# A change to a kernel

A Trainium2 kernel in raw Bass. Each change is traced through the code before it is run; then its result is given, and at the end why.

## The inputs

From the reference program:

~~~python
D_MODEL = 1024
BATCH = 1
SEQ = 1024
DEPTH = 1
CTX_LEN = 256
GRID_W = 64
D_MIX = D_MODEL
D_CONV = D_MIX // 2
D_RWKV = D_MIX - D_CONV
RWKV_HEAD = 64
RWKV_HEADS = D_RWKV // RWKV_HEAD
W_LORA = 64
A_LORA = 64
G_LORA = 128
N_DIR = 2
D_FF = ((8 * D_MODEL // 3 + 127) // 128) * 128
PROJ = 3 * D_CONV + 3 * D_RWKV + W_LORA + A_LORA + G_LORA
RMS_EPS = 1e-6
GN_EPS = 64e-5
DECAY_SCALE = math.exp(-0.5)
HEAD_DIM = 64
FOX_HEADS = 8
SB_HEADS = 4
POOL_GROUPS = 4
POOL_WINDOWS = (2, 4, 8, 16)
POOL_GROUP_DIM = 64
FOX_W = FOX_HEADS * HEAD_DIM
SB_W = SB_HEADS * HEAD_DIM
POOL_W = POOL_GROUPS * POOL_GROUP_DIM
D_MIX_2 = FOX_W + POOL_W + SB_W
Q_BLOCK = 128
EPS = 1e-6
NEG = -1e30
IN_SPLITS = (
    FOX_W, FOX_W, FOX_W, FOX_W,
    FOX_HEADS,
    POOL_W, POOL_W,
    SB_W, SB_W, SB_W, SB_W,
)
D_IN = sum(IN_SPLITS)
_drawn_inputs = setup_inputs
def setup_inputs(seed=0):
    out = dict(first_inputs(seed))
    for name, value in second_inputs(seed + 1).items():
        if name != "x":
            out[name + "_2"] = value
    return out
def setup_inputs(seed=0):
    import zlib
    import numpy as np
    out = dict(_drawn_inputs(seed))
    spreads = {}
    factors = {'ctx': 8.0,
     'c_ctx': 8.0,
     'ada_b': 3.484,
     'rw_w0': 2.736,
     'rw_w_up': 7.157,
     'rw_k_k': 8.0,
     'rw_k_a': 7.414,
     'rw_ln_g': 4.995,
     'rw_ln_b': 8.0,
     'ffn_conv_b': 8.0,
     'norm_g_2': 5.069,
     'q_norm_g_2': 8.0,
     'k_norm_g_2': 8.0,
     'pool_scale_2': 8.0}
    for name, (base, spread) in spreads.items():
        noise = np.random.default_rng([zlib.crc32(name.encode()), seed]).standard_normal(out[name].shape)
        drawn = base * np.exp(spread * noise) if base else spread * noise
        out[name] = __import__('jax').numpy.asarray(drawn.astype(out[name].dtype))
    for name, factor in factors.items():
        out[name] = (out[name] * factor).astype(out[name].dtype)
    return out
~~~

## The kernel

This version passes the check below. Parts that the changes do not touch are left out, as marked.

~~~python
import numpy as np
import concourse.bass as bass
import concourse.mybir as mybir
from contextlib import ExitStack
F32 = mybir.dt.float32
F32R = mybir.dt.float32r
BF16 = mybir.dt.bfloat16
ALU = mybir.AluOpType
ACT = mybir.ActivationFunctionType
P = 128
D = 1024
KD = D // P
SEQ, CTX = 1024, 256
# ... lines 14 to 17 left out
NFF = 22
GRID_W = 64
GRID_H = SEQ // GRID_W
C = 64
# ... lines 22 to 26 left out
BANK = 512
# ... lines 28 to 65 left out
def product(nc, out, w_hi, w_lo, x_hi, x_lo, nk, cols):
    for k in range(nk):
        for n, (w, x) in enumerate(((w_hi, x_hi), (w_hi, x_lo), (w_lo, x_hi))):
            last = nc.tensor.matmul(out, w[:, k, :], x[:, k, cols], start=(k == 0 and n == 0),
                                    stop=(k == nk - 1 and n == 2))
    return last
def projections(nc, d, t):
# ... lines 73 to 79 left out
    MODS, MOD_SLOTS = 32, 4
# ... lines 81 to 107 left out
    before = {name: old for name, old, _ in TILES}
# ... lines 109 to 116 left out
    with ExitStack() as st:
        sem = Sems(nc, st, "b_")
        sb = lambda n, s, dt=F32: st.enter_context(nc.sbuf_tensor("b_" + n, s, dt))
        raw = t["raw_in"]
        with nc.sbuf_tensor("b_ada_in", [P, SLOTS_ADA, NADA], F32) as ada_in:
# ... lines 122 to 126 left out
        gain = sb("gain", [P, 2, KD])
        acc = sb("acc", [P, MOD_SLOTS])
# ... lines 129 to 143 left out
        ps = [st.enter_context(nc.psum_tensor(f"b_ps{n}", [P, BANK], F32)) for n in range(8)]
# ... lines 145 to 150 left out
        h_hi, h_lo = t["h_hi"], t["h_lo"]
# ... lines 152 to 155 left out
        cols = lambda g: slice(GROUPS[g][0], GROUPS[g][0] + GROUPS[g][1])
# ... lines 157 to 170 left out
                sp.wait_ge(sem("made"), job(m, j))
# ... lines 172 to 210 left out
            sp.wait_ge(sem("h_lo"), 3)
# ... lines 212 to 258 left out
                                         pre[x][i][quarter(h, b), :, C // 2 * b:C // 2 * (b + 1)]).then_inc(sem("pb"), 16)
            store_job(m, 5)
            store_conv(m)
            sp.wait_ge(sem("pb"), 256)
# ... lines 263 to 296 left out
                    pe.wait_ge(sem("h_lo"), g + 1)
# ... lines 298 to 430 left out
                act.wait_ge(sem("raw"), 16 * (i + 1))
# ... lines 432 to 452 left out
                        act.wait_ge(sem("made"), job(m, 2 * g + 1))
# ... lines 454 to 475 left out
                    act.wait_ge(sem("made"), job(m, j - 2))
# ... lines 477 to 489 left out
                    act.wait_ge(sem("h_lo"), 3)
# ... lines 491 to 495 left out
                act.wait_ge(sem("gain"), 1)
# ... lines 497 to 501 left out
                a.then_inc(sem("h_hi"), 1)
# ... lines 503 to 616 left out
        def _(pool):
            TT, TS = nc.gpsimd.tensor_tensor, nc.gpsimd.tensor_scalar
# ... lines 619 to 635 left out
                pool.wait_ge(sem("h_hi"), g + 1)
# ... lines 637 to 674 left out
        def _(dve):
            TT, TS, STT = nc.vector.tensor_tensor, nc.vector.tensor_scalar, nc.vector.scalar_tensor_tensor
# ... lines 677 to 716 left out
                TT(ops[:, s, 3, 0:n], kd[:, s, 0:n], pinv[:, s, 0:n], ALU.mult).then_inc(sem("made"), 1)
# ... lines 718 to 720 left out
                    dve.wait_ge(sem("made"), job(n - 1, 2 * g + 1))
# ... lines 722 to 786 left out
                a.then_inc(sem("gain"), 1)
                dve.wait_ge(sem("gain"), 1)
# ... lines 789 to 796 left out
                dve.wait_ge(sem("h_hi"), g + 1)
                dve.wait_ge(sem("full"), g + 1)
                TT(h_lo[:, k0:KD, cols(g)], xin[:, k0:KD, cols(g)], h_hi[:, k0:KD, cols(g)].bitcast(F32),
                   ALU.subtract).then_inc(sem("h_lo"), 1)
# ... lines 801 to 816 left out
            dve.wait_ge(sem("h_hi"), 3)
# ... lines 818 to 883 left out
def scan(nc, d, t):
    DIRS, HEADS = range(2), range(2)
    ROWS = [slice(HEAD * h, HEAD * h + HEAD) for h in HEADS]
    BATCH = 4
# ... lines 888 to 890 left out
    with ExitStack() as st:
        sem = Sems(nc, st, "c_")
        sb = lambda n, s, dt=F32: st.enter_context(nc.sbuf_tensor("c_" + n, s, dt))
# ... lines 894 to 912 left out
        raw = ring("raw", [P, 2, PAIRS, C], 2)
# ... lines 914 to 949 left out
                done = sem(f"w1_raw{n}") if n < 3 else t["ahead"](f"w1_{n}")
# ... lines 951 to 975 left out
                sp.dma_start(nb[:, 0:HB * HB], d["pb"][T].rearrange("x h b n r c -> (x h b n) (r c)")).then_inc(sem("nb"), 16)
# ... lines 977 to 1037 left out
        def _(pe):
            def heads(out, *pairs):
                for q in range(PAIRS):
                    for n, (still, moving) in enumerate(pairs):
                        for rows in ROWS:
                            last = nc.tensor.matmul(out[rows, q], still[rows, q], moving[rows, q],
# ... lines 1044 to 1200 left out
        def _(dve):
            TT, TS, STT = nc.vector.tensor_tensor, nc.vector.tensor_scalar, nc.vector.scalar_tensor_tensor
# ... lines 1203 to 1205 left out
            def chain_y(x, s):
                wait("p_y", x, s + 1 - NCTX)
                wait("yo", 1 - x, 2 * MET - 1 - s - NCTX + 1)
                part = y[:, :, tokens(x, s)]
# ... lines 1210 to 1224 left out
            def tiles(buf, m, row, col):
                n, size = HB // (2 * m), 2 * m * (HB + 1)
                start = row * HB + col
                part = buf[:, 0:n * size].rearrange("p (b z) -> p b z", z=size)
# ... lines 1229 to 1237 left out
            def dots(out, left, right, negate):
# ... lines 1239 to 1242 left out
                for j in range(m):
                    last = TT(cube(term(j)), bc(left[:, :, :, j], 3, m), bc(right[:, :, j], 2, m), ALU.mult)
# ... lines 1245 to 1299 left out
            for s in range(STEPS):
# ... lines 1301 to 1308 left out
                T, part = (s + 6) // BATCH, (s + 6) % BATCH
# ... lines 1310 to 1312 left out
        def _(pool):
# ... lines 1314 to 1318 left out
            for k in range(KD // 2):
# ... lines 1320 to 1322 left out
                nc.gpsimd.tensor_tensor(hc[:, k, 1], hc[:, k, 1].bitcast(F32), hc[:, k, 0].bitcast(F32), ALU.subtract).then_inc(sem("hc_lo"), 1)
            for n in range(3):
# ... lines 1325 to 1327 left out
                nc.gpsimd.tensor_tensor(w1_lo[:, n], w1_raw[:, n % 2], w1_hi[:, n].bitcast(F32), ALU.subtract).then_inc(sem("w1_lo"), 1)
def mix_up(nc, d, t):
    G = range(2)
    CONV = KD // 2
    PLAIN = 2
    ROWS = GRID_H // 2
    cols = lambda g: slice(BANK * g, BANK * (g + 1))
    UP_FIRST = [(0, 0), (1, 0), (0, 1), (1, 1)]
    with ExitStack() as st:
        sem = Sems(nc, st, "e_")
        sb = lambda n, s, dt=F32: st.enter_context(nc.sbuf_tensor("e_" + n, s, dt))
        hc, h2, x1, y = t["hc"], t["h2"], t["x"], t["y"]
# ... lines 1340 to 1342 left out
        with ExitStack() as early:
            at_first = lambda n, s: early.enter_context(nc.sbuf_tensor("e_" + n, s, F32))[:]
# ... lines 1345 to 1347 left out
            g_up, sg = at_first("g_up", [P, CH]), at_first("sg", [P, SEQ])
        raw = sb("raw_up", [P, 2, KD, P])
        main_hi, main_lo = sb("main_hi", [P, 4, CONV, P], F32R), sb("main_lo", [P, 4, CONV, P], F32R)
# ... lines 1351 to 1357 stand in the diff
            whole = [whole0[:], t["whole1"]]
        t_lo_of = sb("t_lo0", [P, KD, BANK], F32R)[:], t["t_lo1"]
        gain = sb("gain", [P, KD])
        means, vars_, gates = (st.enter_context(nc.psum_tensor("e_" + n, [P, 2 * BANK], F32)) for n in ("means", "vars", "gates"))
# ... lines 1362 to 1365 left out
        acc = vars_[:].rearrange("p (h w) -> p h w", w=GRID_W)
        A11, S1, S2, S3, A12, S4, A22 = range(7)
        w_hi = {A11: main_hi[:, 0], S1: main_hi[:, 1], A12: main_hi[:, 2], A22: main_hi[:, 3], S3: late_hi[:, 0], S4: late_hi[:, 1], S2: t["s2_hi"]}
        w_lo = {A11: main_lo[:, 0], S1: main_lo[:, 1], A12: main_lo[:, 2], A22: main_lo[:, 3], S3: late_lo[:, 0], S4: late_lo[:, 1], S2: t["s2_lo"]}
        a_of = {A11: raw[:, 0, 0:CONV], A12: raw[:, 0, CONV:KD], S1: raw[:, 1, 0:CONV], A22: raw[:, 1, CONV:KD]}
        a21 = a_of[S1]
        sums_w = t["sums_w"]
        source = {**{n: a_of[n] for n in (A11, A12, A22)}, S1: sums_w[:, 0], S2: sums_w[:, 1], S3: sums_w[:, 2], S4: sums_w[:, 3]}
        FIRST = (A11, A12, S1, A22)
        made = lambda slot, i: i + 1 if slot in FIRST else i - PLAIN + 1
# ... lines 1376 to 1383 left out
        PRODUCTS = [(A11, b_of(top, 0)), (S1, (t_hi[T1], t_lo[T1])), (S2, (t_hi[T2], t_lo[T2])), (S3, (t_hi[T3], t_lo[T3])),
                    (A12, b_of(low, 0)), (S4, b_of(low, 1)), (A22, (t_hi[T4], t_lo[T4]))]
        READ_BY = ("p1c", "u4", "u2", "c22", "c11", "c12", "c21")
        P1, P5, P6, P7, P2, P3, P4 = range(7)
        made_by = {slot: n + 1 for n, (slot, _) in enumerate(PRODUCTS)}
        base = lambda i: 4 * PLAIN + 7 * (i - PLAIN)
# ... lines 1390 to 1395 stand in the diff
        bonus = [hi_lo.bitcast(F32) for hi_lo in (h2[:, CONV + j, 1] for j in range(PAIRS))]
        block = st.enter_context(nc.Block())
        @block.sync
        def _(sp):
            def load_x(n):
                sp.dma_start(x1[:, n], d["xT"][:, n]).then_inc(sem(f"x{n}"), 16)
# ... lines 1402 to 1427 left out
            sp.dma_start(raw[:], d["w_ffn"][0]).then_inc(sem("raw_first"), 16)
            for g in G:
                sp.wait_ge(sem("added"), 2 * KD + KD * (g + 1))
                sp.dma_start(d["x1s"][:, :, cols(g)], x1[:, :, cols(g)]).then_inc(sem("x_out"), 16)
            def load_up(i):
                sp.wait_ge(sem(f"w_lo{A22}"), i)
# ... lines 1434 to 1440 stand in the diff
                    load_up(i + 1)
                else:
                    sp.wait_ge(sem(f"w_lo{S4}"), made(S4, NFF - 1))
# ... lines 1444 to 1452 stand in the diff
                if j:
                    pe.wait_ge(sem("centred"), j)
# ... lines 1455 to 1464 left out
            def gating(j):
                if j == 0:
                    pe.wait_ge(sem("gate_in"), 32)
                else:
                    pe.wait_ge(sem("gated"), j)
# ... lines 1470 to 1472 left out
            def conv_part(n, g):
# ... lines 1474 to 1481 left out
                mm.then_inc(sem("part"), 1)
            def scan_part(g, n):
# ... lines 1484 to 1492 left out
                mm.then_inc(sem("part"), 1)
# ... lines 1494 to 1529 left out
            for n, (s, g) in enumerate(UP_FIRST):
                for slot in ((A11, A12), (S1, A22))[s]:
                    pe.wait_ge(sem(f"w_lo{slot}"), 1)
# ... lines 1533 to 1582 left out
        def _(act):
            A = nc.scalar.activation
            def w1_high(n):
                act.wait_ge(t["ahead"](f"w1_{n}") if n < 5 else sem(f"w1_raw{n}"), 16)
                act.wait_ge(sem("part"), 2 * (n - 3) + 2)
# ... lines 1588 to 1608 left out
                act.wait_ge(sem("gated"), j + 1)
# ... lines 1610 to 1664 left out
                    act.wait_ge(sem("raw"), 16 * i)
# ... lines 1666 to 1675 left out
            def grid_first(i, g):
# ... lines 1677 to 1679 left out
                A(rows_of(g), as_rows(first_ps[i][g]), ACT.Copy).then_inc(sem("grid_first"), 1)
            def val_first(i, g):
                act.wait_ge(sem("prod"), (2 + 2 * g, 4 + 3 + g)[i])
                A(val[g][i], first_ps[i][2 + g], ACT.Copy).then_inc(sem("val_first"), 1)
            def first_tap(i):
# ... lines 1685 to 1689 left out
                if i:
                    act.wait_ge(sem("silu"), i)
                A(acc, grid[:, 0:GRID_H, 0:GRID_W], ACT.Identity, scale=t["v_ffn_conv_w"][:, i:i + 1],
                  bias=t["v_ffn_conv_b"][:, i:i + 1]).then_inc(sem("first_tap"), 1)
            def first_kept(i):
# ... lines 1695 to 1697 left out
                A(p1c, bank_of(i, P1), ACT.Copy).then_inc(sem("p1c"), 1)
            def silu(i):
                act.wait_ge(sem("conv"), 8 * i + 8)
                if i:
                    act.wait_ge(sem("z"), i)
                A(act_g[:], vars_[:], ACT.Silu).then_inc(sem("silu"), 1)
# ... lines 1704 to 1725 left out
            act.wait_ge(sem("rim"), 1)
# ... lines 1727 to 1739 left out
            silu(0)
# ... lines 1741 to 1747 left out
            for slot in (S1, A12, S4, A22):
                up_high(slot, PLAIN)
            for i in range(PLAIN, NFF):
                first_kept(i)
                for slot in (A11, S1, S2) if i + 1 < NFF else ():
                    up_high(slot, i + 1)
                silu(i - 1)
                for slot in (S3, A12) if i + 1 < NFF else ():
                    up_high(slot, i + 1)
# ... lines 1757 to 1763 stand in the diff
            def w1_low(n):
                pool.wait_ge(sem("w1_hi"), n - 2)
                TT(w1_lo[:, n % 3], w1_raw[:, n % 2], w1_hi[:, n % 3].bitcast(F32), ALU.subtract).then_inc(sem("w1_lo"), 1)
            def w2_low(n):
                pool.wait_ge(sem("w2_hi"), n + 1)
                TT(w2_lo[:, n], w2_raw[:, n % 2], w2_hi[:, n].bitcast(F32), ALU.subtract).then_inc(sem("w2_lo"), 1)
            def mix_low(j):
                pool.wait_ge(sem("mix_hi"), j + 1)
                TT(lo[:, CONV + j], y[:, j], hi[:, CONV + j].bitcast(F32), ALU.subtract).then_inc(sem("mix_lo"), 1)
            def normed_low(g, k):
                pool.wait_ge(sem("n_hi"), KD * g + k + 1)
                TT(lo[:, k, cols(g)], whole[g][:, k], hi[:, k, cols(g)].bitcast(F32), ALU.subtract).then_inc(sem("n_lo1"), 1)
            def up_low(slot, i):
                pool.wait_ge(sem(f"w_hi{slot}"), made(slot, i))
                TT(w_lo[slot], a_of[slot] if i < PLAIN else source[slot], w_hi[slot].bitcast(F32), ALU.subtract).then_inc(sem(f"w_lo{slot}"), 1)
            def sum_w(slot, i):
                at = 4 * (i - PLAIN)
                if slot == S1:
                    pool.wait_ge(sem("raw"), 16 * i)
                    TT(sums_w[:, 0], a21, a_of[A22], ALU.add).then_inc(sem("sum_w"), 1)
                if slot == S2:
                    pool.wait_ge(sem("sum_w"), at + 1)
                    TT(sums_w[:, 1], sums_w[:, 0], a_of[A11], ALU.subtract).then_inc(sem("sum_w"), 1)
                if slot == S3:
                    TT(sums_w[:, 2], a_of[A11], a21, ALU.subtract).then_inc(sem("sum_w"), 1)
                if slot == S4:
                    pool.wait_ge(sem("sum_w"), at + 2)
                    TT(sums_w[:, 3], a_of[A12], sums_w[:, 1], ALU.subtract).then_inc(sem("sum_w"), 1)
            def t_low(n):
# ... lines 1793 to 1795 left out
                TT(t_lo[n], t_whole[n], t_hi[n].bitcast(F32), ALU.subtract).then_inc(sem(f"t_lo{n}"), 1)
# ... lines 1797 to 1812 left out
            pool.wait_ge(sem("part"), 2 * KD)
# ... lines 1814 to 1818 left out
            pool.wait_ge(sem("part"), 4 * KD)
# ... lines 1820 to 1842 left out
        def _(dve):
            TT, STT = nc.vector.tensor_tensor, nc.vector.scalar_tensor_tensor
# ... lines 1845 to 1854 left out
            def gated(j):
                dve.wait_ge(sem("bonus"), j + 1)
                dve.wait_ge(sem("p_gate"), j + 1)
                TT(y[:, j], y[:, j], gates[:], ALU.mult).then_inc(sem("gated"), 1)
            def added(q, n, g):
                dve.wait_ge(sem("part"), q + 1)
# ... lines 1861 to 1881 left out
            def normed_low(g, k):
                dve.wait_ge(sem("n_hi"), KD * g + k + 1)
                TT(lo[:, k, cols(g)], whole[g][:, k], hi[:, k, cols(g)].bitcast(F32), ALU.subtract).then_inc(sem("n_lo0"), 1)
# ... lines 1885 to 1887 left out
            def t_sum(n):
                if n == T1:
                    all_low(0)
                    dve.wait_ge(sem("shifted"), KD + CONV)
                    TT(t_whole[T1], whole[1][:, 0:CONV], whole[0][:, 0:CONV], ALU.subtract).then_inc(sem(f"t_whole{T1}"), 1)
                if n == T3:
                    all_low(1)
                    dve.wait_ge(sem(f"t_whole{T1}"), 1)
                    TT(t_whole[T3], whole[1][:, CONV:KD], whole[1][:, 0:CONV], ALU.subtract).then_inc(sem(f"t_whole{T3}"), 1)
                if n == T2:
                    dve.wait_ge(sem(f"t_whole{T3}"), 1)
                    TT(t_whole[T2], whole[1][:, CONV:KD], t_whole[T1], ALU.subtract).then_inc(sem(f"t_whole{T2}"), 1)
                if n == T4:
                    dve.wait_ge(sem(f"t_whole{T2}"), 1)
                    TT(t_whole[T4], whole[0][:, CONV:KD], t_whole[T2], ALU.subtract).then_inc(sem(f"t_whole{T4}"), 1)
            def t_low(n):
# ... lines 1904 to 1906 left out
                TT(t_lo[n], t_whole[n], t_hi[n].bitcast(F32), ALU.subtract).then_inc(sem(f"t_lo{n}"), 1)
            w_conv = t["v_ffn_conv_w"]
            def taps(i, part):
                for tap in part:
                    dy, dx = tap // 3, tap % 3
                    view = grid[:, dy:dy + GRID_H, dx:dx + GRID_W]
                    wt = w_conv[:, i + tap * NFF:i + tap * NFF + 1]
                    if tap > 1:
                        dve.wait_ge(sem("conv"), 8 * i + tap - 1)
                    else:
                        dve.wait_ge(sem("first_tap"), i + 1)
                    STT(out=acc, in0=view, scalar=wt, in1=acc, op0=ALU.mult, op1=ALU.add).then_inc(sem("conv"), 1)
            def sum_u2(i):
                dve.wait_ge(sem("prod"), base(i) + 1 + P6)
                dve.wait_ge(sem("p1c"), turn(i))
                if i > PLAIN:
                    dve.wait_ge(sem("u3"), turn(i) - 1)
                TT(u2, p1c, bank_of(i, P6), ALU.add).then_inc(sem("u2"), 1)
            def sum_u4(i):
                dve.wait_ge(sem("u2"), turn(i))
                if i > PLAIN:
                    dve.wait_ge(sem("c12"), turn(i) - 1)
                TT(u4, u2, bank_of(i, P5), ALU.add).then_inc(sem("u4"), 1)
# ... lines 1930 to 1939 stand in the diff
                TT(rows_of(0), as_rows(p1c), as_rows(bank_of(i, P2)), ALU.add).then_inc(sem("c11"), 1)
            def c12(i):
                dve.wait_ge(sem("prod"), base(i) + 1 + P3)
                dve.wait_ge(sem("conv"), 8 * i)
                TT(rows_of(1), as_rows(u4), as_rows(bank_of(i, P3)), ALU.add).then_inc(sem("c12"), 1)
# ... lines 1945 to 1951 stand in the diff
                    dve.wait_ge(sem("stored"), 16 * i)
                if i >= PLAIN:
                    dve.wait_ge(sem("c21"), turn(i))
                    dve.wait_ge(sem("c22"), turn(i))
# ... lines 1956 to 1962 stand in the diff
            add_conv(0, 0)
            add_conv(0, 1)
# ... lines 1965 to 1968 left out
            gated(0)
# ... lines 1970 to 1976 left out
            gated(1)
            add_conv(2, 1)
            add_conv(3, 0)
            gated(2)
# ... lines 1981 to 1984 left out
            gated(3)
            add_conv(4, 1)
            for n in range(5, KD):
# ... lines 1988 to 1994 stand in the diff
                fold(0, k)
                add_scan(*((0, k + 1) if k + 1 < KD else (1, 0)))
            dve.wait_ge(sem("gain"), 1)
# ... lines 1998 to 2001 left out
            for k in range(2, KD, 2):
                add_scan(1, 1 + k // 2)
                pre(0, k)
                normed_low(0, k - 2)
# ... lines 2006 to 2011 stand in the diff
                add_scan(1, k)
                fold(1, k)
# ... lines 2014 to 2020 left out
            taps(0, range(1, 9))
            t_low(T1)
            gated_up(0)
            t_low(T3)
            for i in range(PLAIN, NFF):
                taps(i - 1, range(1, 2))
                if i > PLAIN:
                    c21(i - 1)
                taps(i - 1, range(2, 6))
                sum_u2(i)
                taps(i - 1, range(6, 7))
                sum_u4(i)
                taps(i - 1, range(7, 8))
# ... lines 2034 to 2046 stand in the diff
    G0 = [(0, 0, 0), (0, 1, 0), (0, 0, 1), (0, 1, 1)] + [(0, j, b) for j in range(2, KD) for b in range(2)]
    UNITS = G0 + [(1, j, b) for _, j, b in G0]
    NU, NG = len(UNITS), len(G0)
    z_hi, z_lo, z_raw, raw = mem["z_hi"], mem["z_lo"], mem["z_raw"], t["raw_down"]
    stage, r1, r3 = mem["stage"], mem["r1"], mem["r3"]
    h_hi, h_lo, x, gain = mem["h_hi"], mem["h_lo"], t["x"], mem["gain"]
    first_hi, first_lo = ([h[0].rearrange("p k c -> p (k c)")[:, PART * P * i:PART * P * (i + 1)].rearrange("p (k c) -> p k c", c=P)
                           for i in range(2)] for h in (h_hi, h_lo))
    w_hi = [mem["w_hi"][:, i] for i in range(2)] + first_hi
    w_lo = [mem["w_lo"][:, i] for i in range(2)] + first_lo
# ... lines 2057 to 2059 left out
    bank_of = lambda g, j: ps[2] if (g, j) == (1, 1) else ps[(j + (g and j > 1)) % 2]
    ps, sums_ps = mem["ps"], mem["sums_ps"]
    cols = lambda g: slice(BANK * g, BANK * (g + 1))
    final_g = t["v_final_g"]
    squared, total = stage[0:2], stage[2:4]
    def load_w(sp, n):
        g, j, b = UNITS[n]
        sp.wait_ge(sem("w_lo0"), (n - 2) // 2 + 1) if n % 2 == 0 else sp.wait_ge(sem("w_lo1"), (n - 2) // 2 + 1)
        sp.dma_start(raw[:, n % 2], d["w_down"][j][:, PART * b:PART * (b + 1)]).then_inc(sem(f"w_raw{n % 2}"), 16)
    def load_z(sp, m):
        g, j = m // ZT, m % ZT
# ... lines 2071 to 2076 stand in the diff
        rows = slice(2 * n, 2 * n + 2)
        sp.dma_start(x[:, rows, cols(1)], d["x1s"][:, rows, cols(1)]).then_inc(sem("x_in1"), 16)
    def store_x3(sp, g):
# ... lines 2080 to 2096 stand in the diff
            load_w(sp, n)
            if 8 <= n < 12:
                load_x1(sp, n - 8)
        for m in range(2, 4):
            load_z(sp, ZT + m)
        load_w(sp, NG + 2)
        for m in range(4, 6):
            load_z(sp, ZT + m)
        load_w(sp, NG + 3)
        for m in range(6, ZT - 1):
            load_z(sp, ZT + m)
        load_w(sp, NG + 4)
        load_z(sp, 2 * ZT - 1)
# ... lines 2110 to 2123 left out
    def unit_there(pe, n):
        g, j, b = UNITS[n]
        pe.wait_ge(sem(f"w_lo{n % 2}"), n // 2 + 1)
# ... lines 2127 to 2130 left out
    def z_there(pe, g, f):
        pe.wait_ge(sem("z_lo"), g * ZT + f // 2 + 1)
# ... lines 2133 to 2139 left out
    def tensor(pe):
        for g in range(HALVES):
# ... lines 2142 to 2148 left out
            for n in range(NG * g + 4, NG * g + NG):
                unit_there(pe, n)
                for k in range(PART):
                    unit(pe, n, k)
                if n == NG + 6:
# ... lines 2154 to 2166 stand in the diff
        else:
            act.wait_ge(sem(f"w_raw{n % 2}"), 16 * (n // 2))
        if w_before(n) is not None:
            act.wait_ge(sem("unit"), w_before(n) + 1)
        nc.scalar.activation(w_hi[w_slot(n)], raw[:, n % 2], ACT.Copy).then_inc(sem("w_hi"), 1)
    def squares(act, g, k):
        act.wait_ge(sem("added"), g * KD + k + 1)
        if k == 0:
            act.wait_ge(sem("z_lo"), 2 * ZT)
            if g:
                act.wait_ge(sem("h_lo"), KD)
# ... lines 2178 to 2182 left out
    def root(act, g, a):
        r = (r1, r3)[a]
# ... lines 2185 to 2192 left out
        act.wait_ge(sem(f"ln{a}"), g + 1)
        nc.scalar.activation(r, r, ACT.Exp, scale=-0.5).then_inc(sem(("r1", "r3")[a]), 1)
    def high(act, g, k):
# ... lines 2196 to 2209 stand in the diff
        split_w(act, NG)
        for m in range(3):
            split_z(act, ZT + m)
        split_w(act, NG + 1)
        for m in range(3, 5):
            split_z(act, ZT + m)
        split_w(act, NG + 2)
        for m in range(5, 7):
            split_z(act, ZT + m)
        split_w(act, NG + 3)
        for m in range(7, ZT - 1):
            split_z(act, ZT + m)
        split_w(act, NG + 4)
        split_z(act, 2 * ZT - 1)
        split_w(act, NG + 5)
# ... lines 2225 to 2246 left out
        for n in range(NG + 14, NU):
            split_w(act, n)
# ... lines 2249 to 2255 left out
    def gpsimd(pool):
        for n in range(NU):
            if n != 1:
                pool.wait_ge(sem("w_hi"), n + 1)
                nc.gpsimd.tensor_tensor(w_lo[w_slot(n)], raw[:, n % 2], w_hi[w_slot(n)].bitcast(F32),
                                        ALU.subtract).then_inc(sem(f"w_lo{n % 2}"), 1)
    TT, STT = nc.vector.tensor_tensor, nc.vector.scalar_tensor_tensor
# ... lines 2263 to 2269 stand in the diff
            dve.wait_ge(sem(f"x_in{g}"), (16, 64)[g])
        xs = x[:, j, cols(g)]
        STT(out=xs, in0=bank_of(g, j), scalar=t["mod"][:, 0, 40 + j:41 + j], in1=xs, op0=ALU.mult, op1=ALU.add).then_inc(sem("added"), 1)
# ... lines 2273 to 2279 left out
    def mean(dve, g):
        dve.wait_ge(sem("r1"), g + 1)
        TT(r3, r1, r1, ALU.mult).then_inc(sem("m"), 1)
        dve.wait_ge(sem("m"), 2 * g + 1)
        TT(r3, r3, sums_ps[1], ALU.mult).then_inc(sem("m"), 1)
    def both_roots(dve, g):
        dve.wait_ge(sem("r3"), g + 1)
        TT(r3, r3, r1, ALU.mult).then_inc(sem("rr"), 1)
        dve.wait_ge(sem("rr"), g + 1)
    def low_there(eng, g, k):
        if g and k % 2:
            eng.wait_ge(sem("h_lo_pool"), k // 2 + 1)
        else:
            eng.wait_ge(sem("h_lo"), KD + k // 2 + 1 if g else k + 1)
    def normed(dve, g, k):
        if k >= 4:
            low_there(dve, g, k - 4)
        STT(out=stage[k % 4], in0=x[:, k, cols(g)], scalar=gain[:, k:k + 1], in1=r3, op0=ALU.mult, op1=ALU.mult).then_inc(sem("h"), 1)
    def low(dve, g, k):
        dve.wait_ge(sem("h_hi"), g * KD + k + 1)
        TT(h_lo[g][:, k], stage[k % 4], h_hi[g][:, k].bitcast(F32), ALU.subtract).then_inc(sem("h_lo"), 1)
    def gpsimd_tail(pool):
        for k in range(1, KD, 2):
            pool.wait_ge(sem("h_hi"), KD + k + 1)
            nc.gpsimd.tensor_tensor(h_lo[1][:, k], stage[k % 4], h_hi[1][:, k].bitcast(F32), ALU.subtract).then_inc(sem("h_lo_pool"), 1)
    def x3(dve, g, k):
        STT(out=x[:, k, cols(g)], in0=x[:, k, cols(g)], scalar=final_g[:, k:k + 1], in1=r1, op0=ALU.mult, op1=ALU.mult).then_inc(sem("x3"), 1)
    def norm_out(dve, g):
# ... lines 2308 to 2313 left out
            if k + 3 < KD:
                normed(dve, g, k + 3)
        for k in range(KD):
# ... lines 2317 to 2326 stand in the diff
            low_z(dve, m)
        add(dve, 0, KD - 1)
        for m in range(ZT + 7, 2 * ZT):
            low_z(dve, m)
        dve.wait_ge(sem("gain"), 1)
# ... lines 2332 to 2354 left out
def attention(nc, d, t):
# ... lines 2356 to 2379 left out
    cols = lambda g: slice(BANK * g, BANK * (g + 1))
# ... lines 2381 to 2390 left out
    with ExitStack() as st:
        sem = Sems(nc, st, "g_")
        sb = lambda n, s, dt=F32: st.enter_context(nc.sbuf_tensor("g_" + n, s, dt))
# ... lines 2394 to 2407 stand in the diff
            z_lo, down_hi, down_lo = at_first("z_lo", [P, NFF, BANK]), at_first("down_hi", [P, 2, NFF // 2, P]), at_first("down_lo", [P, 2, NFF // 2, P])
        q, k = ([sb(f"{n}{i}", [P, SEQ]) for i in range(2)] for n in "qk")
        vt = [sb(f"vt{i}", [P, QT, P]) for i in range(2)]
# ... lines 2411 to 2423 left out
        ps = [st.enter_context(nc.psum_tensor(f"g_ps{n}", [P, BANK], F32)) for n in range(2)]
        pb = [st.enter_context(nc.psum_tensor(f"g_pb{n}", [P, 2 * BANK], F32)) for n in range(3)]
        ahead_bank = [ps[1][:], pb[0][:, 0:BANK], pb[0][:, BANK:2 * BANK], ps[0][:]]
        turned = [pb[2][:, 0:BANK], pb[2][:, BANK:2 * BANK]]
        piece = lambda n: negc[:, n // 2, BANK * (n % 2):BANK * (n % 2 + 1)]
# ... lines 2429 to 2435 stand in the diff
        acc_part = lambda j, g: acc[j][:, cols(g)] if j >= 3 else x[:, 2 * j + g, BANK:SEQ]
        out_at = lambda p: out[:, p // 4, P * (p % 4):P * (p % 4 + 1)]
        halves = lambda ap: ap.rearrange("p (g c) -> p g c", g=2)
        final_bank = [pb[b][:, cols(g)] for b in range(2) for g in range(2)]
# ... lines 2440 to 2442 left out
        def _(sp):
            def load(w):
                sp.wait_ge(sem("lo"), w - 1)
                sp.dma_start(raw[:, w % 2], d["w2"][w]).then_inc(sem(f"raw{w % 2}"), 16)
            def store(o):
                sp.wait_ge(sem("out_hi"), o + 1)
                sp.dma_start(d["mix2"][0, :, MIX[o]], out_hi.bitcast(F32)).then_inc(sem("stored"), 16)
                sp.wait_ge(sem("out_lo"), o + 1)
                sp.dma_start(d["mix2"][1, :, MIX[o]], out_lo.bitcast(F32)).then_inc(sem("stored"), 16)
# ... lines 2452 to 2455 left out
            def load_x3(j):
                if j < 3:
                    sp.dma_start(x[:, 2 * j:2 * j + 2, BANK:SEQ], halves(d["x3s"][:, j])).then_inc(sem(f"x3_{j}"), 16)
                else:
                    sp.dma_start(acc[j], d["x3s"][:, j]).then_inc(sem(f"x3_{j}"), 16)
# ... lines 2461 to 2466 left out
            for w in range(2):
                sp.wait_ge(down["sem"](f"w_lo{w}"), down["units"] // 2)
                sp.dma_start(raw[:, w], d["w2"][w]).then_inc(t["ahead"](f"w2_{w}"), 16)
# ... lines 2470 to 2489 left out
            for n in range(LAST):
# ... lines 2491 to 2494 left out
                if n == LAST - 1:
# ... lines 2496 to 2498 left out
                    sp.wait_ge(sem("stored"), 32 * (2 + n))
# ... lines 2500 to 2502 left out
            sp.wait_ge(sem("stored"), 32 * (2 + LAST))
            load_mixed(1 + LAST, sem("mixed_last"))
            load(OUT0 + 3)
            sp.wait_ge(sem("silu"), 2 + 2 * TURNS)
# ... lines 2507 to 2523 left out
                    pe.wait_ge(sem("read"), c - 3 if c <= NAHEAD else c)
# ... lines 2525 to 2545 left out
                pe.wait_ge(sem("read"), chunk[(f"v{m}", g)] + 1)
# ... lines 2547 to 2563 left out
                    pe.wait_ge(sem("read"), chunk[(f"k{n}", p // 4)] + 1)
# ... lines 2565 to 2594 left out
                    pe.wait_ge(sem("gated"), i)
# ... lines 2596 to 2610 left out
                    pe.wait_ge(sem("read"), len(CHUNKS))
# ... lines 2612 to 2620 left out
                mm.then_inc(sem("part"), 1)
# ... lines 2622 to 2653 left out
            pe.wait_ge(sem("read"), NAHEAD)
# ... lines 2655 to 2691 left out
                        act.wait_ge(sem("part"), 2 * (w - 2 - OUT0) + 2)
# ... lines 2693 to 2700 left out
                A(sq[:, 0, cols(g)], src, ACT.Copy).then_inc(sem("read"), 1)
# ... lines 2702 to 2710 left out
                      ).then_inc(sem("read"), 1)
                else:
                    act.wait_ge(sem("silu"), 2 + 2 * m)
                    if m >= 2:
                        act.wait_ge(sem("gated"), QT * (m - 1))
# ... lines 2716 to 2721 left out
                    A(vt[m % 2][:, 4 * g:4 * g + 4].rearrange("p b c -> p (b c)"), there(f"t{m}", g), ACT.Copy).then_inc(sem("read"), 1)
# ... lines 2723 to 2726 left out
                        act.wait_ge(sem("read"), chunk[(("sq", "sk")[x] + str(m), 1)] + 1)
# ... lines 2728 to 2741 left out
                    act.wait_ge(sem("stored"), 32 * o)
                A(halves(out_hi), out, ACT.Copy).then_inc(sem("out_hi"), 1)
            def split_m3(g):
                act.wait_ge(sem("gated"), LAST * QT + 4 * (g + 1))
# ... lines 2746 to 2753 left out
            act.wait_ge(down["sem"]("x3_stored"), 16)
# ... lines 2755 to 2762 left out
                A(px[:, j, cols(g)], there(PX[j], g), ACT.Copy).then_inc(sem("read"), 1)
            read_ff(0)
            read_px(0, 0)
            act.wait_ge(down["sem"]("w_lo1"), down["units"] // 2)
# ... lines 2767 to 2772 left out
            act.wait_ge(sem("read"), 3)
# ... lines 2774 to 2782 left out
                    act.wait_ge(sem("silu"), 1)
# ... lines 2784 to 2823 left out
            pool.wait_ge(down["sem"]("w_lo0"), down["units"] // 2)
# ... lines 2825 to 2828 left out
                    pool.wait_ge(sem("stored"), 32 * o)
# ... lines 2830 to 2857 left out
        def _(dve):
            TT, TS, STT = nc.vector.tensor_tensor, nc.vector.tensor_scalar, nc.vector.scalar_tensor_tensor
# ... lines 2860 to 2862 left out
                dve.wait_ge(sem("read"), chunk[(FF, 1)] + 1)
# ... lines 2864 to 2871 left out
                dve.wait_ge(sem("read"), chunk[(PX[j], 1)] + 1)
# ... lines 2873 to 2884 left out
            def silu(n, g, dst):
                dve.wait_ge(sem("read"), chunk[(n, g)] + 1)
                return STT(out=dst[:, cols(g)], in0=dst[:, cols(g)], scalar=1.0, in1=sq[:, 0, cols(g)], op0=ALU.add, op1=ALU.mult)
            def pool_out(j):
                dve.wait_ge(sem("silu"), j + 1)
# ... lines 2890 to 2893 left out
                    dve.wait_ge(down["sem"]("x3_stored"), 32)
# ... lines 2895 to 2899 left out
                dve.wait_ge(sem("read"), chunk[(f"{AT[p][0]}{m}", g)] + 1)
                dve.wait_ge(sem("silu"), 2 + 2 * m)
# ... lines 2902 to 2918 left out
                    a.then_inc(sem("silu"), 1)
# ... lines 2920 to 2950 left out
                dve.wait_ge(sem("part"), c + 1)
# ... lines 2952 to 2961 left out
            def gated(i):
                n, p = i // QT, i % QT
                qs = slice(P * p, P * (p + 1))
                dve.wait_ge(sem("silu"), 2 + 2 * n + 2)
# ... lines 2966 to 2975 left out
                a.then_inc(sem("gated"), 1)
                if p == QT - 1:
                    dve.wait_ge(sem("gated"), i + 1)
# ... lines 2979 to 2991 left out
                a.then_inc(sem("silu"), 1)
# ... lines 2993 to 3031 left out
def program(nc):
# ... lines 3033 to 3035 left out
    with ExitStack() as whole:
        ahead = Sems(nc, whole, "ahead_")
        keep = lambda st, n, s, dt=F32, **k: st.enter_context(nc.sbuf_tensor(n, s, dt, **k))[:]
# ... lines 3039 to 3048 left out
        with ExitStack() as mixer:
# ... lines 3050 to 3054 left out
            with ExitStack() as st:
                t["raw_in"] = keep(st, "raw_in", [P, KD, P])
                t["c_row"] = keep(st, "c_row", [P, D])
                with nc.sbuf_tensor("h_spare", [P, 2, KD, TOK], F32) as spare:
                    t["h_spare"] = spare[:]
                t["h_hi"], t["h_lo"] = keep(st, "h_hi", [P, KD, TOK], F32R), keep(st, "h_lo", [P, KD, TOK], F32R)
                projections(nc, d, t)
            scan(nc, d, t)
        with ExitStack() as rest:
            with nc.sbuf_tensor("x", [P, KD, SEQ], F32, side="right") as x:
                t["x"] = x[:]
            t["w_2"] = keep(rest, "w_2", [P, KD, SEQ], F32R, side="right")
            with ExitStack() as st:
                t["h2"] = keep(st, "h2", [P, KD, 2, SEQ], F32R)
                t["h2_hi"], t["h2_lo"] = (t["h2"][:, :, a] for a in range(2))
                with ExitStack() as w_out:
                    t["w2_raw"] = keep(w_out, "w_out_raw", [P, 2, KD // 2, P], side="right")
# ... lines 3072 to 3078 stand in the diff
                    t["combine"] = keep(up, "combine", [P, 7, BANK], side="right")
                t["raw_down"] = keep(rest, "raw_down", [P, 2, NFF // 2, P], side="right")
                mix_up(nc, d, t)
            attention(nc, d, t)
def constants():
    row, col = np.arange(P)[:, None], np.arange(P)[None, :]
    s, u = (np.arange(P) % C)[:, None], np.arange(C)[None, :]
    tri = lambda keep: keep.astype(np.float32)
    parts = {"ident": np.eye(P), "ones": np.ones((P, P)), "headones": tri(row // HEAD == col // HEAD),
             "negcausal": -1e30 * tri(col > row), "negstrict": -1e30 * tri(col >= row)}
    before = [s < u, s > u]
# ... lines 3090 to 3146 left out
~~~

## The check

Each version is built for the chip and then run in the instruction-level simulator with its race detector on. The run must end, and the outputs must be finite and agree with the reference within bounds. A version can fail by a data race, a semaphore race, a deadlock, NaN or inf, wrong values, a read of memory that it has not written, or a refusal by the build. The simulator fills memory that was never written with NaN and refuses most reads of bytes that still belong to an earlier tile.

## Change 1, to the kernel above

~~~diff
--- before.py
+++ after.py
@@ -1351,7 +1351,7 @@
         with ExitStack() as norming:
             squared, total = (norming.enter_context(nc.sbuf_tensor("e_" + n, [P, 2, BANK], F32))[:] for n in ("squared", "total"))
         late_hi, late_lo = sb("late_hi", [P, 2, CONV, P], F32R), sb("late_lo", [P, 2, CONV, P], F32R)
-        grid = sb("grid", [P, GRID_H + 2, GRID_W + 2])
+        grid = t["grid"]
         act_g = sb("act_g", [P, SEQ])
         z = sb("z", [P, SEQ])
         with nc.sbuf_tensor("e_whole0", [P, KD, BANK], F32) as whole0:
@@ -1390,6 +1390,9 @@
         bank_of = lambda i, n: banks[(7 * (i - PLAIN) + n) % NB]
         p1c, u2, u4 = (t["combine"][:, n] for n in range(3))
         val = [[t["combine"][:, 3 + 2 * g + n] for n in range(2)] for g in G]
+        t["conv_sum"] = acc
+        t["z_ahead"] = [raw[:, m].rearrange("p k c -> p (k c)").rearrange("p (n c) -> p n c", c=BANK) for m in range(2)]
+        val_of = lambda g, i: x1[:, g, BANK:SEQ] if i == NFF - 1 else val[g][i % 2]
         rows_of = lambda g: grid[:, 1 + ROWS * g:1 + ROWS * (g + 1), 1:1 + GRID_W]
         as_rows = lambda ap: ap.rearrange("p (h w) -> p h w", w=GRID_W)
         shift = t["mod"][:, 0, 24:32]
@@ -1434,7 +1437,7 @@
                 sp.dma_start(raw[:], d["w_ffn"][i]).then_inc(sem("raw"), 16)
             def store(i):
                 sp.wait_ge(sem("z"), i + 1)
-                sp.dma_start(d["zs"][i], z[:]).then_inc(sem("stored"), 16)
+                sp.dma_start(d["zs"][i], z[:]).then_inc(sem("stored") if i < NFF - 2 else t["ahead"]("z_stored"), 16)
             load_up(1)
             for i in range(1, NFF):
                 if i + 1 < NFF:
@@ -1444,9 +1447,12 @@
                     sp.wait_ge(sem("prod"), base(NFF - 1) + made_by[S2])
                     for s in range(2):
                         sp.dma_start(t["raw_down"][:, s], d["w_down"][s][:, 0:NFF // 2]).then_inc(t["ahead"](f"down{s}"), 16)
+                    sp.wait_ge(sem(f"w_lo{A22}"), made(A22, NFF - 1))
+                    sp.wait_ge(sem("stored"), 16 * 4)
+                    for m in range(2):
+                        sp.dma_start(t["z_ahead"][m], d["zs"][2 * m:2 * m + 2, :, cols(0)].rearrange("n p c -> p n c")).then_inc(t["ahead"](f"z{m}"), 16)
                 store(i - 1)
-            store(NFF - 1)
-            sp.wait_ge(sem("stored"), 16 * NFF)
+            sp.wait_ge(sem("stored"), 16 * (NFF - 2))
         @block.tensor
         def _(pe):
             def mean(j):
@@ -1757,7 +1763,6 @@
                 first_tap(i)
                 for slot in (S4, A22) if i + 1 < NFF else ():
                     up_high(slot, i + 1)
-            silu(NFF - 1)
         @block.gpsimd
         def _(pool):
             TT = nc.gpsimd.tensor_tensor
@@ -1930,10 +1935,10 @@
             def sum_u3(i):
                 dve.wait_ge(sem("prod"), base(i) + 1 + P7)
                 dve.wait_ge(sem("z"), i - 1)
-                TT(val[0][i % 2], u2, bank_of(i, P7), ALU.add).then_inc(sem("u3"), 1)
+                TT(val_of(0, i), u2, bank_of(i, P7), ALU.add).then_inc(sem("u3"), 1)
             def c22(i):
                 dve.wait_ge(sem("u4"), turn(i))
-                TT(val[1][i % 2], u4, bank_of(i, P7), ALU.add).then_inc(sem("c22"), 1)
+                TT(val_of(1, i), u4, bank_of(i, P7), ALU.add).then_inc(sem("c22"), 1)
             def c11(i):
                 dve.wait_ge(sem("prod"), base(i) + 1 + P2)
                 dve.wait_ge(sem("conv"), 8 * i)
@@ -1945,7 +1950,7 @@
             def c21(i):
                 dve.wait_ge(sem("prod"), base(i) + 1 + P4)
                 dve.wait_ge(sem("u3"), turn(i))
-                TT(val[0][i % 2], val[0][i % 2], bank_of(i, P4), ALU.add).then_inc(sem("c21"), 1)
+                TT(val_of(0, i), val_of(0, i), bank_of(i, P4), ALU.add).then_inc(sem("c21"), 1)
             def gated_up(i):
                 dve.wait_ge(sem("silu"), i + 1)
                 if i:
@@ -1956,7 +1961,7 @@
                 else:
                     dve.wait_ge(sem("val_first"), 2 * i + 2)
                 for g in G:
-                    a = TT(z[:, cols(g)], act_g[:, cols(g)], val[g][i % 2], ALU.mult)
+                    a = TT(z[:, cols(g)], act_g[:, cols(g)], val_of(g, i), ALU.mult)
                 a.then_inc(sem("z"), 1)
             centred(0)
             centred(1)
@@ -1988,7 +1993,6 @@
                 for g in G:
                     add_conv(n, g)
             STT(out=gain[:], in0=t["mod"][:, 0, 32:40], scalar=1.0, in1=t["v_norm2_g"], op0=ALU.add, op1=ALU.mult).then_inc(sem("gain"), 1)
-            nc.vector.memset(grid[:], 0.0).then_inc(sem("rim"), 1)
             add_scan(0, 0)
             add_scan(0, 1)
             for k in range(1, KD):
@@ -2006,6 +2010,7 @@
                 pre(0, k + 1)
                 fold(1, 1 + k // 2)
             add_scan(1, 5)
+            nc.vector.memset(grid, 0.0).then_inc(sem("rim"), 1)
             normed_low(0, KD - 2)
             fold(1, 5)
             for k in range(6, KD):
@@ -2034,13 +2039,13 @@
                 sum_u3(i)
                 taps(i - 1, range(8, 9))
                 c22(i)
+                if i == NFF - 1:
+                    gated_up(i - 1)
                 c11(i)
                 c12(i)
-                gated_up(i - 1)
-            taps(NFF - 1, range(1, 2))
+                if i < NFF - 1:
+                    gated_up(i - 1)
             c21(NFF - 1)
-            taps(NFF - 1, range(2, 9))
-            gated_up(NFF - 1)
 def ffn_down(nc, d, t, sem, mem):
     HALVES, ZT = 2, NFF // 2
     PART = NFF // 2
@@ -2071,6 +2076,26 @@
         if m >= 2:
             sp.wait_ge(sem("z_lo"), m - 1)
         sp.dma_start(z_raw[:, m % 2], d["zs"][2 * j:2 * j + 2, :, cols(g)].rearrange("n p c -> p n c")).then_inc(sem(f"z_raw{m % 2}"), 16)
+    grid, acc, act_g, last = t["grid"], t["conv_sum"], mem["gated"], NFF - 1
+    z_raw_of = lambda m: t["z_ahead"][m] if m < 2 else z_raw[:, m % 2]
+    def taps_late(dve, part):
+        for tap in part:
+            if tap > 1:
+                dve.wait_ge(sem("conv_late"), tap - 1)
+            STT(out=acc, in0=grid[:, tap // 3:tap // 3 + GRID_H, tap % 3:tap % 3 + GRID_W],
+                scalar=t["v_ffn_conv_w"][:, last + tap * NFF:last + tap * NFF + 1], in1=acc, op0=ALU.mult, op1=ALU.add).then_inc(sem("conv_late"), 1)
+    def silu_late(act):
+        act.wait_ge(sem("conv_late"), 8)
+        nc.scalar.activation(act_g.rearrange("p (h w) -> p h w", w=GRID_W), acc, ACT.Silu).then_inc(sem("silu_late"), 1)
+    def gated_late(dve):
+        dve.wait_ge(sem("silu_late"), 1)
+        by_half = act_g.rearrange("p (g c) -> p g c", c=BANK)
+        TT(by_half, by_half, x[:, 0:2, BANK:SEQ], ALU.mult).then_inc(sem("z_late"), 1)
+    def store_late(sp):
+        sp.wait_ge(sem("z_late"), 1)
+        sp.dma_start(d["zs"][last], act_g).then_inc(sem("z_stored"), 16)
+        sp.wait_ge(sem("z_stored"), 16)
+        sp.wait_ge(t["ahead"]("z_stored"), 16)
     def load_x(sp, g):
         sp.dma_start(x[:, :, cols(g)], d["x1s"][:, :, cols(g)]).then_inc(sem(f"x_in{g}"), 16)
     def load_x1(sp, n):
@@ -2080,17 +2105,18 @@
         sp.wait_ge(sem("x3"), KD * (g + 1))
         sp.dma_start(d["x3s"][:, :, cols(g)], x[:, :, cols(g)]).then_inc(sem("x3_stored"), 16)
     def sync(sp):
-        for m in range(2):
-            load_z(sp, m)
+        load_z(sp, 2)
+        load_z(sp, 3)
         load_x(sp, 0)
         load_w(sp, 2)
         load_w(sp, 3)
-        for m in range(2, 8):
+        for m in range(4, 8):
             load_z(sp, m)
         load_w(sp, 4)
         for m in range(8, 10):
             load_z(sp, m)
         load_w(sp, 5)
+        store_late(sp)
         for m in range(10, ZT + 2):
             load_z(sp, m)
         for n in range(6, NG + 2):
@@ -2154,13 +2180,16 @@
                     square_sums(pe, 0)
     def split_z(act, m):
         g, j = m // ZT, m % ZT
-        act.wait_ge(sem(f"z_raw{m % 2}"), 16 * (m // 2 + 1))
+        if m < 2:
+            act.wait_ge(t["ahead"](f"z{m}"), 16)
+        else:
+            act.wait_ge(sem(f"z_raw{m % 2}"), 16 * (m // 2))
         if g:
             if j < ZT - 1:
                 act.wait_ge(sem("z_free"), 2 * j + 2 if 2 * j + 1 < PART else 2 * j + 1)
             else:
                 act.wait_ge(sem("unit"), NG)
-        nc.scalar.activation(z_hi[:, 2 * j:2 * j + 2], z_raw[:, m % 2], ACT.Copy).then_inc(sem("z_hi"), 1)
+        nc.scalar.activation(z_hi[:, 2 * j:2 * j + 2], z_raw_of(m), ACT.Copy).then_inc(sem("z_hi"), 1)
     def split_w(act, n):
         if n < 2:
             act.wait_ge(t["ahead"](f"down{n}"), 16)
@@ -2196,14 +2225,18 @@
         act.wait_ge(sem("h"), g * KD + k + 1)
         nc.scalar.activation(h_hi[g][:, k], stage[k % 4], ACT.Copy).then_inc(sem("h_hi"), 1)
     def scalar(act):
-        for n in range(2):
-            split_w(act, n)
-        for m in range(4):
+        split_w(act, 0)
+        split_z(act, 0)
+        split_w(act, 1)
+        for m in range(1, 4):
             split_z(act, m)
         split_w(act, 2)
         split_z(act, 4)
         split_w(act, 3)
-        for m in range(5, ZT):
+        for m in range(5, 9):
+            split_z(act, m)
+        silu_late(act)
+        for m in range(9, ZT):
             split_z(act, m)
         for n in range(4, NG):
             split_w(act, n)
@@ -2263,7 +2296,7 @@
     def low_z(dve, m):
         j = m % ZT
         dve.wait_ge(sem("z_hi"), m + 1)
-        TT(z_lo[:, 2 * j:2 * j + 2], z_raw[:, m % 2], z_hi[:, 2 * j:2 * j + 2].bitcast(F32), ALU.subtract).then_inc(sem("z_lo"), 1)
+        TT(z_lo[:, 2 * j:2 * j + 2], z_raw_of(m), z_hi[:, 2 * j:2 * j + 2].bitcast(F32), ALU.subtract).then_inc(sem("z_lo"), 1)
     def add(dve, g, j):
         dve.wait_ge(sem("unit"), UNITS.index((g, j, 1)) + 1)
         if j == 0:
@@ -2317,10 +2350,18 @@
             x3(dve, g, k)
     def vector(dve):
         TT(gain, final_g, t["v_norm_g_2"], ALU.mult).then_inc(sem("gain"), 1)
+        taps_late(dve, range(1, 3))
+        low_z(dve, 0)
         dve.wait_ge(sem("w_hi"), 2)
         TT(w_lo[1], raw[:, 1], w_hi[1].bitcast(F32), ALU.subtract).then_inc(sem("w_lo1"), 1)
-        for m in range(ZT):
+        for m in range(1, 7):
             low_z(dve, m)
+            taps_late(dve, range(m + 2, m + 3))
+        low_z(dve, 7)
+        low_z(dve, 8)
+        gated_late(dve)
+        low_z(dve, 9)
+        low_z(dve, 10)
         for j in range(KD - 1):
             add(dve, 0, j)
         for m in range(ZT, ZT + 7):
@@ -2394,14 +2435,15 @@
         x, raw_down = t["x"], t["raw_down"]
         raw = raw_down[:, :, 0:KD]
         w_hi, w_lo = ([t["w_2"][:, :, 2 * P * i + P * a:2 * P * i + P * (a + 1)] for i in range(2)] for a in range(2))
-        h0_hi, h0_lo = sb("h0_hi", [P, KD, BANK], F32R), sb("h0_lo", [P, KD, BANK], F32R)
         with nc.sbuf_tensor("g_z_hi", [P, NFF, BANK], F32R) as z_hi:
             z_hi = z_hi[:]
         h1_hi, h1_lo = sb("h1_hi", [P, KD, BANK], F32R), sb("h1_lo", [P, KD, BANK], F32R)
         out_hi, out_lo = sb("out_hi", [P, SEQ], F32R)[:], sb("out_lo", [P, SEQ], F32R)[:]
         gs0 = sb("gs0", [P, SEQ])
+        h0_hi = sb("h0_hi", [P, KD, BANK], F32R)
+        v = sb("v", [P, SEQ])
         negc = sb("negc", [P, 2, SEQ])
-        v = sb("v", [P, SEQ])
+        h0_lo = sb("h0_lo", [P, KD, BANK], F32R)
         gain = sb("gain", [P, KD])
         with ExitStack() as early:
             at_first = lambda n, s: early.enter_context(nc.sbuf_tensor("g_" + n, s, F32R))[:]
@@ -2429,7 +2471,7 @@
         h_hi, h_lo, ident = [h0_hi[:], h1_hi[:]], [h0_lo[:], h1_lo[:]], t["c_ident"]
         down = ffn_down(nc, d, t, Sems(nc, st, "f_"), {
             "z_hi": z_hi, "z_lo": z_lo, "z_raw": negc[:].rearrange("p s (n c) -> p s n c", c=BANK), "w_hi": down_hi, "w_lo": down_lo,
-            "stage": [piece(n) for n in range(4)], "r1": v[:, 0:BANK], "r3": v[:, BANK:SEQ], "h_hi": h_hi, "h_lo": h_lo, "gain": gain[:],
+            "stage": [piece(n) for n in range(4)], "r1": v[:, 0:BANK], "r3": v[:, BANK:SEQ], "h_hi": h_hi, "h_lo": h_lo, "gain": gain[:], "gated": v[:],
             "ps": [pb[1][:, cols(g)] for g in range(2)] + [ps[0][:]], "sums_ps": turned})
         m_hi, m_lo = h_hi, h_lo
         acc = [None] * 3 + [sq[:, 0], sq[:, 1], rstd[:, 0], rstd[:, 1], v[:]]
@@ -3072,7 +3114,10 @@
                     t["w2_hi"], t["w2_lo"] = (keep(w_out, n, [P, KD, KD // 2, P], F32R, side="right") for n in ("w_out_hi", "w_out_lo"))
                 with ExitStack() as up:
                     t["sums_w"] = keep(up, "sums_w", [P, 4, KD // 2, P], side="right")
-                    t["s2_hi"], t["s2_lo"] = (keep(up, n, [P, KD // 2, P], F32R, side="right") for n in ("s2_hi", "s2_lo"))
+                    t["s2_hi"] = keep(up, "s2_hi", [P, KD // 2, P], F32R, side="right")
+                    keep(up, "beside_grid", [P, 2 * P], side="right")
+                    t["grid"] = keep(up, "grid", [P, GRID_H + 2, GRID_W + 2], side="right")
+                    t["s2_lo"] = keep(up, "s2_lo", [P, KD // 2, P], F32R, side="right")
                     with nc.sbuf_tensor("whole1", [P, KD, BANK], F32, side="right") as whole1:
                         t["whole1"] = whole1[:]
                     t["t_lo1"] = keep(up, "t_lo1", [P, KD, BANK], F32R, side="right")
~~~

### Trace

1. Hunks in order.
- `grid` becomes `t["grid"]`.
- New `t["conv_sum"] = acc` (PSUM `vars_`), `t["z_ahead"]` (views of `e_raw_up`), `val_of` (upper columns of `x1` for i = 21).
- `store(20)` increments `ahead z_stored`.
- Two DMAs from `zs[0:4]` into `z_ahead`; `store(21)` removed; the last wait becomes `stored >= 320`.
- `silu(21)` removed.
- `sum_u3`, `c22`, `c21`, `gated_up` use `val_of`.
- The `grid` memset moves later.
- `gated_up(20)` moves earlier; `taps(21)` and `gated_up(21)` removed.
- New `taps_late`, `silu_late`, `gated_late`, `store_late`, with semaphores `conv_late`, `silu_late`, `z_late`, `z_stored`.
- `sync` of `ffn_down` starts at `load_z(2)`; `split_z` and `low_z` use `z_raw_of`; ACT and DVE orders change.
- `attention` reorders `h0_hi`, `v`, `negc`, `h0_lo`; `"gated": v[:]`.
- `program` allocates `beside_grid` and `grid` on the right side, inside `up`.

2. Counts at the end of `mix_up`. The SP loop runs `store(0)` to `store(20)`; i < 20 gives 20 increments, 320, matching `16 * (NFF - 2)`. The new wait `stored >= 64` sits at i = 21, after `store(19)` was issued. `gated_up(i)` waits `stored >= 16 * i` and `store(i)` waits `z >= i + 1`, so one store is in flight at a time and `zs[0:4]` has landed. `made(A22, 21)` = 22 is reached by `up_low(A22, 21)`. The other readers of `raw` (A11, A12, the sums behind S1 to S4) come earlier in the Pool and ACT orders; `w_lo{S4}` is also waited. The Pool order is left out.

3. Does the earlier `gated_up(20)` block? It needs `silu >= 21`; `silu(20)` needs `conv >= 168`, given by `taps(20, range(8, 9))` just before. ACT runs `first_kept(21)` then `silu(20)`, neither needing `c11(21)`. `c21 >= turn(20)` came at the head of the trip. No cycle forms.

4. `val_of(g, 21)` writes `x1[:, g, 512:1024]`, which the `x1s` store read. `gated_late` reads `x[:, 0:2, BANK:SEQ]`; `x1` and `x` are both `t["x"]`. `load_x(0)` writes only `cols(0)`; `load_x1` follows `store_late` on SP, behind `z_late >= 1`. The wait on `x_out` is left out.

5. The z ring. `load_z(2)` waits `z_lo >= 1`, `load_z(3)` `z_lo >= 2`. Slot 0 is loaded at m = 2, 4, ..., so `split_z(2)` waits 16, m = 4 waits 32, m = 21 waits `z_raw1 >= 160` after loads 3, 5, ..., 21, ten of them. `load_z(m)` waits `low_z(m - 2)`, the last reader of its slot. The counts agree.

6. Is there a cycle through `store_late`? DVE order: taps 1, 2, `low_z(0)`, `w_lo[1]`, then `low_z(1..6)` with taps 3 to 8, giving `conv_late` = 8. ACT: `split_z(0..8)`, `silu_late`, `split_z(9)`. `load_z(8)` needs `z_lo >= 7`, `load_z(9)` `z_lo >= 8`, both before `gated_late`. `load_w(4)` needs `w_lo0 >= 2` from Pool unit 2; `load_w(5)` needs `w_lo1 >= 2` from unit 3; `split_w(2)` and `split_w(3)` precede `silu_late`, and with slots for `first_hi` their `unit` waits are decided in `w_before`, left out. `load_z(10)` reads `zs[20:22]` after both `z_stored` waits. `z_late` arrives, so SP proceeds.

7. Does `acc` survive? `vars_` is the second of `means`, `vars_`, `gates`, two banks each: banks 2 and 3 if allocation is in order. In `attention`, `ps[0]`, `ps[1]` take banks 0 and 1, `pb[0]` banks 2 and 3, `pb[1]` 4 and 5, `pb[2]` 6 and 7. `ffn_down` uses `pb[1]`, `ps[0]` and `pb[2]`, so banks 2 and 3 stay free until `ahead_bank`, whose PE waits are left out. `first_tap(21)` wrote `acc` under the name `vars_` in the earlier block. Tap 1 has no wait and relies on the block end.

8. Does `grid` survive? Right side, per partition: `x` 32 KiB is released at once, `w_2` takes the same position or the next. `up` closes before `raw_down` is allocated, so `raw_down` (2 x 11 x 128 x 4 = 11264 bytes) overlays the start of `up`: `sums_w` 8192, `s2_hi` 2048, `beside_grid` 1024, total 11264. `grid` begins exactly past it, 18 x 66 x 4 = 4752 bytes. The `down{s}` DMAs therefore miss `grid`. `s2_lo` leaves the `raw_down` range, which only removes an overlap.

9. The moved memset. `grid` now overlays `w_out` space: `w_out_raw` 4096 bytes, then `w_out_hi` 16384 at [8, 4, 128], 2048 per index n. `grid` covers 11264 to 16016, that is offsets 7168 to 11920 of `w2_hi`, indices n = 3, 4, 5. Who reads them last? `scan_part(g, n)` matmuls, for g = 1. The memset follows `add_scan(1, 5)`, which through `added` waits `part >= q + 1`; the Trainium skill, "TensorE: Matmul & The Clock Gate", states that matmuls complete in program order, so parts (1, 3) to (1, 5) are done. `w2_low(n)` on Pool precedes those matmuls. The write is ordered for n ≤ 5, and n = 6 starts at 12288, outside. `s2_lo` now covers 16016 to 18064, indices 5 and 6 of `w2_hi`; it is first written for i = 2, and Pool has `part >= 4 * KD` earlier. ACT waits `rim >= 1` before writing `grid`, after its norm work; DVE reaches the memset without needing `grid_first`.

10. Do left-side tiles of `attention` overlay `raw_up` or `grid` too early? `z_ahead` lies in `e_raw_up`, above `h2` (64 KiB) in `mix_up`; `attention` starts lower, since `st` holding `h2` may be closed. Order: `z_hi` released (44 KiB), `h1_hi`, `h1_lo` 32 KiB, `out_hi`, `out_lo`, `gs0` 12 KiB, total 44; `h0_hi` 44 to 60, `v` 60 to 64, `negc` 64 to 72, `h0_lo` 72 to 88. With the same base, `raw_up` (8 KiB, 64 to 72) coincides with `negc`, whose view is `z_raw`; `z_ahead[m]` is then `z_raw[:, m]`. `load_z(2)` waits `z_lo >= 1`, after `split_z(0)` and `low_z(0)`, which closes the overwrite. Lines 1340 to 1342, which could shift the base, are left out.

11. `store(20)` is in flight across the block end, reading `e_z`. After `raw_up`: `main_hi`, `main_lo` 72 to 88, `late_hi`, `late_lo` 88 to 96 (overlaying the released `squared`, `total`), `act_g` 96 to 100, `z` 100 to 104. In `attention`, `gain` is at 88, then `z_lo` from 88 KiB + 32 bytes, 2 KiB per row: `z` overlays rows 5 to 7. `low_z(2)` writes rows 4 and 5, row 5 spanning 98 KiB + 32 to 100 KiB + 32, so its last 32 bytes reach `z`; `low_z(3)` writes rows 6 and 7, all inside but the last 32 bytes of row 7. Is `store(20)` complete? `low_z(2)` waits `z_hi >= 3`, behind `z_raw0 >= 16` from `load_z(2)`. The only wait on `ahead z_stored` is in `store_late`, after `low_z(7)`. The Trainium skill, "DMA: Bandwidth & Descriptors", says completion on one issuing engine is not first-in first-out, so `load_z(2)` finishing says nothing firm about `store(20)`. The offsets rest on equal bases and on no further allocations in the left-out lines; the match of `negc` with `raw_up` supports them.

12. Reads under old names. `acc`, `grid` and `z_ahead` are read under the names that wrote them. `acc` shares bytes with the newer `pb[0]`, unwritten until later. `v` is first written by `silu_late`; `r1` comes after `z_lo >= 22`, but its order against the `store_late` read passes through `load_z(10)`, which closes it. Operands are legal: one PSUM input per DVE instruction.

13. Weighing. Counts close and no cycle was found. The open access is the DVE write of `z_lo` rows 5 to 7 against the in-flight read of `e_z` by `store(20)`, with no printed wait between them. It would be present on every schedule if the layout of step 11 holds. The forecast is a data race at `low_z(2)` or `low_z(3)`.

Verdict before the run: it fails with a data race (chance of passing: 42 in 100).

### Result

The version passed the check. It also gave the right result on a Trainium2 chip.

## Why change 1 passed

A near version read memory that it had not written, or went out of bounds:

~~~text
RuntimeError: Attempt to read data for psum tensor g_pb0 (id: 24) accessed memory that's potentially conflicting with
  - e_vars (line 1361, 
~~~

From that version to this one (the hunks that bear on the fault; 3 others are left out):

~~~diff
--- before.py
+++ after.py
@@ -1391,4 +1391,6 @@
         p1c, u2, u4 = (t["combine"][:, n] for n in range(3))
         val = [[t["combine"][:, 3 + 2 * g + n] for n in range(2)] for g in G]
+        t["conv_sum"] = acc
+        t["z_ahead"] = [raw[:, m].rearrange("p k c -> p (k c)").rearrange("p (n c) -> p n c", c=BANK) for m in range(2)]
         val_of = lambda g, i: x1[:, g, BANK:SEQ] if i == NFF - 1 else val[g][i % 2]
         rows_of = lambda g: grid[:, 1 + ROWS * g:1 + ROWS * (g + 1), 1:1 + GRID_W]
@@ -2076,5 +2077,6 @@
             sp.wait_ge(sem("z_lo"), m - 1)
         sp.dma_start(z_raw[:, m % 2], d["zs"][2 * j:2 * j + 2, :, cols(g)].rearrange("n p c -> p n c")).then_inc(sem(f"z_raw{m % 2}"), 16)
-    grid, acc, act_g, last = t["grid"], mem["acc"], mem["gated"], NFF - 1
+    grid, acc, act_g, last = t["grid"], t["conv_sum"], mem["gated"], NFF - 1
+    z_raw_of = lambda m: t["z_ahead"][m] if m < 2 else z_raw[:, m % 2]
     def taps_late(dve, part):
         for tap in part:
@@ -2470,6 +2472,5 @@
         down = ffn_down(nc, d, t, Sems(nc, st, "f_"), {
             "z_hi": z_hi, "z_lo": z_lo, "z_raw": negc[:].rearrange("p s (n c) -> p s n c", c=BANK), "w_hi": down_hi, "w_lo": down_lo,
-            "stage": [piece(n) for n in range(4)], "r1": v[:, 0:BANK], "r3": v[:, BANK:SEQ], "h_hi": h_hi, "h_lo": h_lo, "gain": gain[:],
-            "acc": pb[0][:].rearrange("p (h w) -> p h w", w=GRID_W), "gated": v[:],
+            "stage": [piece(n) for n in range(4)], "r1": v[:, 0:BANK], "r3": v[:, BANK:SEQ], "h_hi": h_hi, "h_lo": h_lo, "gain": gain[:], "gated": v[:],
             "ps": [pb[1][:, cols(g)] for g in range(2)] + [ps[0][:]], "sums_ps": turned})
         m_hi, m_lo = h_hi, h_lo
~~~

The work of chunk `NFF - 1` now crosses a block end. The convolution sum is started in PSUM by `first_tap` in `mix_up`, through `acc = vars_[:].rearrange(...)`, and finished by `taps_late` in `ffn_down`, whose first instruction reads it as `in1=acc`.

The deciding rule comes from the check and the message: most reads of bytes that still belong to an earlier tile are refused. `t["conv_sum"] = acc` and `grid, acc, act_g, last = t["grid"], t["conv_sum"], ...` keep that read under the tensor that wrote it.

The near version passed `"acc": pb[0][:].rearrange(...)` instead. Nothing had written `g_pb0` yet, and the message names exactly that pair: `g_pb0` read, `e_vars` the owner. The refused instruction is likely tap 1 of `taps_late`. That version on a chip: not run. `z_raw_of` applies the same device to `t["z_ahead"]`.

The second tight place is `store(20)`, which may still be reading `z` when `low_z(2)` writes `z_lo` over it. `low_z(2)` waits `z_hi >= 3`, and `split_z(2)` waits `z_raw0 >= 16` from `load_z(2)`, issued later on the same SP queue. The Trainium skill, "DMA: Bandwidth & Descriptors", states that within one queue of one DMA engine a later descriptor's completion means the earlier one has finished reading. This likely closes the overlap; no message says what the race detector counted.

The trace in hindsight. Step 11 went wrong: "so `load_z(2)` finishing says nothing firm about `store(20)`". Its offsets recount correctly on the equal bases that it assumed (`z` at 100 to 104 KiB, `z_lo` rows 5 to 7); lines 1340 to 1342, which could shift them, are left out. It took the page's warning on completion order without checking its condition: the example is a later DMA on one engine against an earlier one on 16. `z[:]` and `z_raw[:, m % 2]` both lead with 128 partitions, which by that page gives 16 engines if the DRAM side of `zs` matches, as the `"n p c -> p n c"` view suggests. The hazard also needed only the read of `z` to be over, not the write to `zs`, which `store_late` waits for separately. Step 13 then ranked the open question as a forecast.

Step 9 assumed the direction in which `side="right"` lays out `w2_hi`; reversed, `grid` covers n = 2 to 4, still behind `add_scan(1, 5)`. Steps 7 and 12 had `acc` right.

To carry over. When work is moved across a block end, check that carried bytes are read under the tensor that wrote them. Before calling an in-flight store a race, separate its read side from its write side, and check whether the overwrite waits on a later DMA from the same queue that uses the same DMA engines.
